# Start-up phase: the first modulation partial sums shared among GpSimd, VectorE and TensorE, and the first projection's weights loaded in two halves

A Trainium2 kernel in raw Bass, reviewed for correctness before it was run.

## The reference

~~~python
import math
import jax
import jax.numpy as jnp
from jax import lax
import numpy as np
D_MODEL = 1024
BATCH = 1
SEQ = 256
DEPTH = 1
HEAD_DIM = D_MODEL // 16
N_FOX_HEADS = 8
N_MOBA_HEADS = 8
FOX_WIDTH = N_FOX_HEADS * HEAD_DIM
MOBA_WIDTH = N_MOBA_HEADS * HEAD_DIM
IN_COLS = 3 * FOX_WIDTH + N_FOX_HEADS + 3 * MOBA_WIDTH + 2 * D_MODEL
Q_BLOCK = 128
MOBA_BLOCK = 256
MOBA_TOPK = 3
MOBA_Q_CHUNK = 32
PEER_HEADS = 8
PEER_N_KEYS = 128
PEER_N_EXPERTS = PEER_N_KEYS * PEER_N_KEYS
PEER_TOPK = 16
PEER_QUERY_DIM = 256
PEER_HALF = PEER_QUERY_DIM // 2
PEER_TOKEN_CHUNK = 128
EPS = 1e-6
NEG = -1e30
kernel_name = "hybrid_fox_moba_peer_adaln_block"
def rms_norm(x, g):
    xf = x.astype(jnp.float32)
    y = xf * lax.rsqrt(jnp.mean(xf * xf, axis=-1, keepdims=True) + EPS)
    return (y * g.astype(jnp.float32)).astype(x.dtype)
def fox_attention(q, k, v, log_f):
    B, H, S, d = q.shape
    F = jnp.cumsum(log_f, axis=-1)
    nq = S // Q_BLOCK
    qb = q.reshape(B, H, nq, Q_BLOCK, d).transpose(2, 0, 1, 3, 4)
    Fq = F.reshape(B, H, nq, Q_BLOCK).transpose(2, 0, 1, 3)
    kpos = jnp.arange(S)
    scale = d ** -0.5
    def block(args):
        qi, Fi, i = args
        s = jnp.einsum('bhqd,bhkd->bhqk', qi, k).astype(jnp.float32) * scale
        s = s + Fi[..., None] - F[:, :, None, :]
        qpos = i * Q_BLOCK + jnp.arange(Q_BLOCK)
        s = jnp.where(kpos[None, :] <= qpos[:, None], s, NEG)
        p = jax.nn.softmax(s, axis=-1).astype(v.dtype)
        return jnp.einsum('bhqk,bhkd->bhqd', p, v)
    out = lax.map(block, (qb, Fq, jnp.arange(nq)))
    return out.transpose(1, 2, 0, 3, 4).reshape(B, H, S, d)
def moba_attention(q, k, v, slopes):
    B, H, S, d = q.shape
    nb = -(-S // MOBA_BLOCK)
    s_pad = nb * MOBA_BLOCK
    pad = ((0, 0), (0, 0), (0, s_pad - S), (0, 0))
    qp, kp, vp = jnp.pad(q, pad), jnp.pad(k, pad), jnp.pad(v, pad)
    kb = kp.reshape(B, H, nb, MOBA_BLOCK, d)
    vb = vp.reshape(B, H, nb, MOBA_BLOCK, d)
    k_mean = jnp.mean(kb.astype(jnp.float32), axis=3)
    n_sel = min(MOBA_TOPK, nb - 1)
    C = MOBA_Q_CHUNK
    nc = s_pad // C
    qc = qp.reshape(B, H, nc, C, d).transpose(2, 0, 1, 3, 4)
    scale = d ** -0.5
    offs = jnp.arange(MOBA_BLOCK)
    b_idx = jnp.arange(B)[:, None, None, None]
    h_idx = jnp.arange(H)[None, :, None, None]
    slope4 = slopes.astype(jnp.float32)[None, :, None, None]
    slope5 = slope4[..., None]
    def chunk(args):
        qi, ci = args
        t0 = ci * C
        bt = t0 // MOBA_BLOCK
        qpos = t0 + jnp.arange(C)
        k_own = lax.dynamic_index_in_dim(kb, bt, axis=2, keepdims=False)
        v_own = lax.dynamic_index_in_dim(vb, bt, axis=2, keepdims=False)
        own_pos = bt * MOBA_BLOCK + offs
        dist_own = (qpos[:, None] - own_pos[None, :]).astype(jnp.float32)
        s_own = jnp.einsum('bhqd,bhkd->bhqk', qi, k_own).astype(jnp.float32) * scale - slope4 * dist_own
        s_own = jnp.where(dist_own >= 0, s_own, NEG)
        if n_sel == 0:
            p = jax.nn.softmax(s_own, axis=-1).astype(v.dtype)
            return jnp.einsum('bhqk,bhkd->bhqd', p, v_own)
        gate = jnp.einsum('bhqd,bhnd->bhqn', qi.astype(jnp.float32), k_mean)
        gate = jnp.where(jnp.arange(nb) < bt, gate, NEG)
        _, sel = lax.top_k(gate, n_sel)
        k_g = kb[b_idx, h_idx, sel]
        v_g = vb[b_idx, h_idx, sel]
        sel_pos = sel[..., None] * MOBA_BLOCK + offs
        dist_sel = (qpos[None, None, :, None, None] - sel_pos).astype(jnp.float32)
        s_sel = jnp.einsum('bhqd,bhqnkd->bhqnk', qi, k_g).astype(jnp.float32) * scale - slope5 * dist_sel
        s_sel = jnp.where((sel < bt)[..., None], s_sel, NEG)
        logits = jnp.concatenate([s_sel.reshape(B, H, C, n_sel * MOBA_BLOCK), s_own], axis=-1)
        p = jax.nn.softmax(logits, axis=-1).astype(v.dtype)
        p_sel = p[..., :n_sel * MOBA_BLOCK].reshape(B, H, C, n_sel, MOBA_BLOCK)
        p_own = p[..., n_sel * MOBA_BLOCK:]
        return (jnp.einsum('bhqnk,bhqnkd->bhqd', p_sel, v_g)
                + jnp.einsum('bhqk,bhkd->bhqd', p_own, v_own))
    out = lax.map(chunk, (qc, jnp.arange(nc)))
    return out.transpose(1, 2, 0, 3, 4).reshape(B, H, s_pad, d)[:, :, :S]
def peer_ffn(h, w_q, sub_keys, u_tab, v_tab):
    B, S, D = h.shape
    T = B * S
    ht = h.reshape(T, D)
    q = (ht @ w_q).reshape(T, PEER_HEADS, 2, PEER_HALF)
    sc = jnp.einsum('thpc,hpnc->thpn', q, sub_keys).astype(jnp.float32)
    s1, i1 = lax.top_k(sc[:, :, 0], PEER_TOPK)
    s2, i2 = lax.top_k(sc[:, :, 1], PEER_TOPK)
    cand = (s1[..., :, None] + s2[..., None, :]).reshape(T, PEER_HEADS, PEER_TOPK * PEER_TOPK)
    cand_id = (i1[..., :, None] * PEER_N_KEYS + i2[..., None, :]).reshape(T, PEER_HEADS, PEER_TOPK * PEER_TOPK)
    top_s, pos = lax.top_k(cand, PEER_TOPK)
    eid = jnp.take_along_axis(cand_id, pos, axis=-1)
    g = jax.nn.softmax(top_s, axis=-1).astype(h.dtype)
    nc = T // PEER_TOKEN_CHUNK
    def chunk(args):
        hc, ec, gc = args
        a = jnp.einsum('cd,chkd->chk', hc, u_tab[ec])
        w = gc * jax.nn.gelu(a)
        return jnp.einsum('chk,chkd->cd', w, v_tab[ec])
    y = lax.map(chunk, (ht.reshape(nc, PEER_TOKEN_CHUNK, D),
                        eid.reshape(nc, PEER_TOKEN_CHUNK, PEER_HEADS, PEER_TOPK),
                        g.reshape(nc, PEER_TOKEN_CHUNK, PEER_HEADS, PEER_TOPK)))
    return y.reshape(B, S, D)
def setup_inputs(seed: int = 0) -> dict:
    key = jax.random.key(seed)
    ks = jax.random.split(key, 20)
    D = D_MODEL
    nrm = lambda k, shape, s: jax.random.normal(k, shape, jnp.float32) * s
    return {
        "x": nrm(ks[0], (BATCH, SEQ, D), 1.0),
        "c": nrm(ks[1], (BATCH, D), 1.0),
        "w_ada": nrm(ks[2], (DEPTH, D, 6 * D), D ** -0.5),
        "b_ada": nrm(ks[3], (DEPTH, 6 * D), 0.02),
        "norm1_g": 1.0 + nrm(ks[4], (DEPTH, D), 0.05),
        "w_in": nrm(ks[5], (DEPTH, D, IN_COLS), D ** -0.5),
        "b_fgate": jnp.linspace(1.0, 4.0, N_FOX_HEADS, dtype=jnp.float32)[None, :] + nrm(ks[6], (DEPTH, N_FOX_HEADS), 0.1),
        "fox_q_g": 1.0 + nrm(ks[7], (DEPTH, HEAD_DIM), 0.05),
        "fox_k_g": 1.0 + nrm(ks[8], (DEPTH, HEAD_DIM), 0.05),
        "moba_q_g": 1.0 + nrm(ks[9], (DEPTH, HEAD_DIM), 0.05),
        "moba_k_g": 1.0 + nrm(ks[10], (DEPTH, HEAD_DIM), 0.05),
        "w_up_fox": nrm(ks[11], (DEPTH, FOX_WIDTH, D), FOX_WIDTH ** -0.5),
        "w_up_moba": nrm(ks[12], (DEPTH, MOBA_WIDTH, D), MOBA_WIDTH ** -0.5),
        "w_out": nrm(ks[13], (DEPTH, D, D), D ** -0.5),
        "norm2_g": 1.0 + nrm(ks[14], (DEPTH, D), 0.05),
        "w_peer_q": nrm(ks[15], (DEPTH, D, PEER_HEADS * PEER_QUERY_DIM), D ** -0.5),
        "peer_sub_keys": nrm(ks[16], (DEPTH, PEER_HEADS, 2, PEER_N_KEYS, PEER_HALF), PEER_HALF ** -0.5),
        "peer_u": nrm(ks[17], (DEPTH, PEER_N_EXPERTS, D), D ** -0.5),
        "peer_v": nrm(ks[18], (DEPTH, PEER_N_EXPERTS, D), (PEER_HEADS * PEER_TOPK) ** -0.5),
    }
def reference(x, c, w_ada, b_ada, norm1_g, w_in, b_fgate, fox_q_g, fox_k_g, moba_q_g, moba_k_g,
              w_up_fox, w_up_moba, w_out, norm2_g, w_peer_q, peer_sub_keys, peer_u, peer_v):
    B, S, D = x.shape
    slopes = 2.0 ** (-8.0 * jnp.arange(1, N_MOBA_HEADS + 1, dtype=jnp.float32) / N_MOBA_HEADS)
    split_at = list(np.cumsum([FOX_WIDTH, FOX_WIDTH, FOX_WIDTH, N_FOX_HEADS,
                               MOBA_WIDTH, MOBA_WIDTH, MOBA_WIDTH, D_MODEL]))
    def heads(t, n_h):
        return t.reshape(B, S, n_h, HEAD_DIM).transpose(0, 2, 1, 3)
    def merge_heads(t):
        return t.transpose(0, 2, 1, 3).reshape(B, S, -1)
    silu_c = jax.nn.silu(c)
    for l in range(DEPTH):
        mod = (silu_c @ w_ada[l] + b_ada[l])[:, None, :]
        shift1, scale1, gate1, shift2, scale2, gate2 = jnp.split(mod, 6, axis=-1)
        h = rms_norm(x, norm1_g[l]) * (1.0 + scale1) + shift1
        z = h @ w_in[l]
        q_a, k_a, v_a, f_a, q_b, k_b, v_b, g_a, g_b = jnp.split(z, split_at, axis=-1)
        q_a = rms_norm(heads(q_a, N_FOX_HEADS), fox_q_g[l])
        k_a = rms_norm(heads(k_a, N_FOX_HEADS), fox_k_g[l])
        log_f = jax.nn.log_sigmoid((f_a + b_fgate[l]).astype(jnp.float32)).transpose(0, 2, 1)
        y_a = merge_heads(fox_attention(q_a, k_a, heads(v_a, N_FOX_HEADS), log_f))
        q_b = rms_norm(heads(q_b, N_MOBA_HEADS), moba_q_g[l])
        k_b = rms_norm(heads(k_b, N_MOBA_HEADS), moba_k_g[l])
        y_b = merge_heads(moba_attention(q_b, k_b, heads(v_b, N_MOBA_HEADS), slopes))
        mixed = jax.nn.sigmoid(g_a) * (y_a @ w_up_fox[l]) + jax.nn.sigmoid(g_b) * (y_b @ w_up_moba[l])
        x = x + gate1 * (mixed @ w_out[l])
        h2 = rms_norm(x, norm2_g[l]) * (1.0 + scale2) + shift2
        x = x + gate2 * peer_ffn(h2, w_peer_q[l], peer_sub_keys[l], peer_u[l], peer_v[l])
    return x
_drawn_inputs = setup_inputs
def setup_inputs(seed=0):
    import zlib
    import numpy as np
    out = dict(_drawn_inputs(seed))
    spreads = {}
    factors = {'b_ada': 3.555,
     'norm1_g': 3.81,
     'fox_q_g': 8.0,
     'fox_k_g': 8.0,
     'moba_q_g': 8.0,
     'moba_k_g': 8.0,
     'norm2_g': 7.963}
    for name, (base, spread) in spreads.items():
        noise = np.random.default_rng([zlib.crc32(name.encode()), seed]).standard_normal(out[name].shape)
        drawn = base * np.exp(spread * noise) if base else spread * noise
        out[name] = jnp.asarray(drawn.astype(out[name].dtype))
    for name, factor in factors.items():
        out[name] = (out[name] * factor).astype(out[name].dtype)
    return out
~~~

## The kernel before

This version passed the check below.

Parts that the change does not touch are left out, as marked.

~~~python
import math
from contextlib import ExitStack
import concourse.bass as bass
from concourse import mybir
F32 = mybir.dt.float32
F32R = mybir.dt.float32r
U32 = mybir.dt.uint32
I32 = mybir.dt.int32
ALU = mybir.AluOpType
ACT = mybir.ActivationFunctionType
AX_X = mybir.AxisListType.X
P = 128
EPS = 1e-6
NEG = -1e30
HD = 64
HEADS = 8
TOPK = 16
LISTS = 2 * HEADS
WIDE = 4
NARROW = 4
NCAND = WIDE * TOPK + (TOPK - WIDE) * NARROW
NW = 4
NHI = 6
NLO = 4
ND = 8
NB = 6
NS = 3
QA, VA, KA, QB, KB, VB = range(6)
QK = (QA, KA, QB, KB)
NZ_QKV = 6
LAG = 2
HEAD_PAIRS = HEADS // 2
LOW_ROW = 32
NZ = 10
NGATE = NZ - NZ_QKV
ADA = 12
ADA_FIRST = 4
ADA_PE = ((5, 6, 7), (5, 6, 7), (5, 6, 7), (3, 6, 7))
PLAIN = 4
MOD_ROW = (0, 2, 1, 4)
ADA_DURING = {QA: 4, KA: 5}
ITEMS = [(t, g, p) for t in range(2) for g in range(2) for p in range(HEAD_PAIRS)]
ALL_STEPS = len(ITEMS) + LAG + 1
ADA_LATE = {3: 6, 6: 7, 10: 8, 14: 9}
GATE2 = (10, 11)
ADA_LATE_FIRST = min(ADA_LATE.values())
ADA_STEP = (3, 3, 3, 2, 3, 2, 2, 2, 2, 2, 2, 2, 2, 3, 2, 2, 2, 2, 7)
GATE_STEP = (2, 2, 2, 2, 2, 3, 3, 2, 2, 1, 1, 2, 1, 1, 1, 2, 2, 1, 0)
PAIRS = TOPK // 2
OUT_PARTS = (((0, 512), (512, 256), (768, 256)), ((0, 512), (512, 512)))
OUT_BLOCKS = [(n, k) for half in range(2) for n in range(2) for k in range(4 * half, 4 * half + 4)]
NO = 6
O_AHEAD = 4
EARLY = 8
ROWS = 2 * HEADS * TOPK
SPLIT = 2
ALONE = 4
Y_PARTS = [[slice(0, 512), slice(512, 1024)], [slice(0, 512), slice(512, 768), slice(768, 1024)]]
LAST_PART = (1, 2)
def y_parts_before(t):
    return sum(len(parts) for parts in Y_PARTS[:t])
GROUPS = [[(0, 1), (1, 1), (2, 2), (4, 2), (6, 2)], [(0, 2), (2, 2), (4, 2), (6, 2)]]
SLOT = {
    "h2T1": 2,
    "queries": ((None, 1, 3, 5, 13, 16, 25, 28), (7, 10, 19, 22, 31, 34, 37, 40)),
    "keys": ((None, 2, 6, 18, 30), (42, 50, 58, 70)),
    "pairs": ((None, 2, 8, 20, 32), (44, 52, 60, 72)),
    "experts": ((None, 3, 10, 22, 34), (46, 54, 62, 74)),
}
NORM2_ROOT = 1
BUFFERS = [("R2a", 0), ("R2b", 0), ("R3a", 0), ("R3b", 0), ("G", 0), ("R0a", 0), ("R0b", 0), ("R1a", 0),
# ... lines 72 to 95 left out
def z_order(tiles):
    items = []
    behind = []
    for c in range(NZ_QKV):
        items += [("z", c, t) for t in range(tiles)]
        if c - 1 in ADA_DURING:
            items.append(("ada", ADA_DURING[c - 1]))
        if c == QA:
            items.append("f")
        if c == KB:
# ... lines 106 to 109 left out
def psum_plan(tiles):
# ... lines 111 to 128 left out
    for t in range(tiles):
        later += [(slot, 1, query_items(t, m)) for m, slot in enumerate(SLOT["queries"][t]) if slot is not None]
    for _, _, keys in sorted(later, key=lambda entry: entry[:2]):
        items += keys
# ... lines 133 to 135 left out
def block_kernel(nc, x, small, b_ada, b_fgate, norm2_g, ada_t, in_t, up_t, out_t, peer_t, keys_t, peer_uv, out):
    T, D = x.shape[1], x.shape[2]
    TILES = T // P
    KD = D // P
    HALF = D // 2
    NG = TILES * HEADS
    GW = HEADS * HD
# ... lines 143 to 146 left out
    assert TILES == 2 and KD == 8 and GW == 512 and NG * TOPK == ROWS
    chunks = [("ada", n) for n in range(ADA_FIRST)]
    chunks += [("z", QA), ("z", VA), ("ada", 4), ("z", KA), ("ada", 5), ("z", QB), ("z", KB), ("z", VB)]
    chunks += [("z", 6), ("ada", 6), ("z", 7), ("ada", 7), ("z", 8), ("ada", 8), ("ada", 9), ("z", 9), ("ada", 10), ("ada", 11)]
    chunks += [("up", 0), ("up", 1), ("out", 0), ("out", 1)]
    chunk_no = {key: n for n, key in enumerate(chunks)}
    assert [chunk_no[key] % NW for key in (("up", 0), ("up", 1), ("out", 0), ("out", 1))] == [2, 3, 0, 1]
    table = plan_buffers()
    with ExitStack() as ctx:
        def sb(name, shape, dt=F32):
            return ctx.enter_context(nc.sbuf_tensor(name, shape, dt))
        def sem(name):
            return ctx.enter_context(nc.semaphore(name))
        ring = sb("ring", [P, NW, KD, 512])
        kz = sb("kz", [P, 2, HEAD_PAIRS, 2, T])
        v_sb = sb("v_sb", [P, TILES, 2, GW])
        with ExitStack() as first:
            def sb_first(name, shape):
                return first.enter_context(nc.sbuf_tensor(name, shape, F32R))
# ... lines 166 to 177 left out
        spare = sb("spare", [P, 2 * D])
        pads = diag[:, 0, 0:(KD + 1) * (2 * ADA_FIRST - 1)].rearrange("p (k c) -> p k c", k=KD + 1)
        mod_rows = diag[0:ADA_FIRST, 4:8, :].rearrange("p a n -> p (a n)")
        x_sb = sb("x_sb", [P, TILES, D])
        gates = sb("gates", [P, TILES, 4, 512])
# ... lines 183 to 188 left out
        qT = x_sb[:].rearrange("p t d -> p (t d)").rearrange("p (g a t) -> p g a t", g=2, t=T)
        tmp = sb("tmp", [P, 2, 512])
        xn_row1 = extra[:, 0:D]
        flat = score[:, 0:2, :, :].rearrange("p i a n -> p (i a n)")
        g2_row = flat[:, 0:D]
        qn = flat.rearrange("p (a n) -> p a n", n=512)
        sums_first = flat.rearrange("p (a n) -> p a n", a=2)
        cand = flat[:, 0:2 * NCAND].rearrange("p (h n) -> p h n", h=2)
        i16f = flat[:, 256:256 + 4 * TOPK].rearrange("p (l k) -> p l k", k=TOPK)
# ... lines 198 to 207 left out
        def ada_sums(n):
            r, h = MOD_ROW[(n - ADA_FIRST) // 2], n % 2
            return rows[:, r, h * HALF:(h + 1) * HALF]
        yT = sb("yT", [P, TILES, 2, 4, P])
# ... lines 212 to 217 left out
        group_no = {(t, n): n + t * len(GROUPS[0]) for t in range(TILES) for n in range(len(GROUPS[t]))}
        silu = sb("silu", [P, KD])
        mod = sb("mod", [P, 16])
        a1 = sb("a1", [P, KD])
# ... lines 222 to 249 left out
        banks = [ctx.enter_context(nc.psum_tensor(f"bank{b}", [P, 512], F32)) for b in range(NB)]
        ps_y = ctx.enter_context(nc.psum_tensor("ps_y", [P, D], F32))
        K_flat = kz[:].rearrange("p g a j t -> p (g a j t)")
        K_rows = K_flat.rearrange("p (s d) -> p s d", d=2 * D)
        K_chunk = K_flat.rearrange("p (k n) -> p k n", n=512)
        ring_rows = ring[:].rearrange("p a k n -> p (a k n)").rearrange("p (s d) -> p s d", d=2 * D)
        places = {"V": v_sb[:].rearrange("p t g n -> p (t g n)"), "E": extra[:],
                  "G": gates[:, 1, :, :].rearrange("p a n -> p (a n)"),
# ... lines 258 to 260 left out
                  "Ka": K_rows[:, 0, :], "Kb": K_rows[:, 1, :]}
        for r in range(NW):
            places[f"R{r}a"] = ring_rows[:, 2 * r, :]
            places[f"R{r}b"] = ring_rows[:, 2 * r + 1, :]
# ... lines 265 to 272 left out
            return (4 * quarter + l % 4) * P
        halves = peer_uv.rearrange("r (a d) -> (r a) d", d=D)
        def blocks_of(place):
            return place.rearrange("p (k n) -> p k n", n=512)
        peer_runs = [[K_chunk], [blocks_of(places["V"]), blocks_of(spare[:])],
                     [blocks_of(extra[:]), blocks_of(yT[:, 0].rearrange("p g b n -> p (g b n)")),
                      blocks_of(fx[:].rearrange("p a n -> p (a n)")),
                      blocks_of(score[:, 2].rearrange("p j n -> p (j n)"))],
                     [blocks_of(sc[:, 12 * P:16 * P]), blocks_of(yT[:, 1].rearrange("p g b n -> p (g b n)")),
                      K_chunk[:, 0:5, :]]]
        peer_from = [[sum(run.shape[1] for run in runs[:r]) for r in range(len(runs) + 1)] for runs in peer_runs]
        def peer_block(m, k):
            return next(run[:, k - first, :] for run, first in zip(peer_runs[m], peer_from[m]) if k < first + run.shape[1])
        s_small = sem("small_loaded")
        s_bf = sem("forget_bias_loaded")
        s_x = sem("x_loaded")
        s_chunk = [sem(f"chunk_landed{n}") for n in range(NW)]
        s_peer = [sem(f"query_weights_landed{n}") for n in range(4)]
        s_keys = sem("sub_keys_landed")
        s_zero = sem("rows_zeroed")
        s_zero_f = sem("forget_rows_zeroed")
        s_zero_k = sem("other_heads_rows_of_keys_zeroed")
        s_bias = sem("ada_bias_rows_loaded")
        s_acc = sem("ada_partials_ready")
        s_ada_half = sem("first_half_of_chunk_landed")
        s_summed = sem("ada_partials_summed")
        s_mod_rows = sem("first_modulation_rows_copied")
        s_mod_cols = sem("first_modulation_columns_ready")
        s_a1 = sem("norm1_factors_ready")
        s_gate = sem("gate_product_ready")
        s_gz = sem("gate_logits_ready")
        s_sigmoid = sem("gate_ready")
        s_const = sem("constants_ready")
        s_pool = sem("pool_step")
        s_dve = sem("dve_step")
        s_item = sem("psum_item_ready")
        s_bank = [sem(f"bank_read{b}") for b in range(NB)]
        s_sig = sem("sigmoid_c_ready")
        s_silu = sem("silu_ready")
        s_wf_hi = sem("forget_weights_hi_ready")
        s_wf_lo = sem("forget_weights_lo_ready")
        s_sq = sem("squares_ready")
        s_var = sem("variance_ready")
        s_root = sem("root_ready")
        s_xn = sem("row_ready_for_transpose")
        s_fneg = sem("minus_abs_f_ready")
        s_fexp = sem("exp_f_ready")
        s_fone = sem("one_plus_exp_ready")
        s_fln = sem("log_ready")
        s_F = sem("F_ready")
# ... lines 323 to 375 left out
        def await_read(eng, key):
            if key in turned_no:
                eng.wait_ge(s_turned_read, turned_no[key] + 1)
            else:
                eng.wait_ge(s_bank[plan[key] % NB], plan[key] // NB + 1)
        def await_chunk_read(eng, n):
            what, m = chunks[n]
            if what == "ada" and m < ADA_FIRST:
                eng.wait_ge(s_summed, m + 1)
            elif what == "ada":
                eng.wait_ge(s_acc, m + 1)
            elif m == QA:
                await_item(eng, ("z", QA, TILES - 1))
            else:
                eng.wait_ge(s_w_lo, (m + 1) * KD - PLAIN)
# ... lines 391 to 412 left out
            return [n // KD * TILES + t for n in gate_blocks(u) if n % KD == KD - 1 for t in range(TILES)]
        block = ctx.enter_context(nc.Block())
        @block.sync
        def _(sp):
            def chunk(n):
                what, m = chunks[n]
                if n >= NW:
                    await_chunk_read(sp, n - NW)
                dst = ring[:, n % NW, :, :]
                src = {"ada": ada_t, "z": in_t, "up": up_t, "out": out_t}[what][m]
                sp.dma_start(dst, src).then_inc(s_chunk[n % NW], 16)
            def peer_run(m, r):
                first, last = peer_from[m][r:r + 2]
                sp.dma_start(peer_runs[m][r], peer_t[m, :, first:last, :]).then_inc(s_peer[m], 16)
            sp.dma_start(sm[:], small).then_inc(s_small, 16)
            sp.dma_start(x_sb[:], x[0].rearrange("(t p) d -> p t d", p=P)).then_inc(s_x, 16)
            for n in range(ADA_FIRST - 1):
                chunk(n)
            n, part = ADA_FIRST - 1, KD // 2
            sp.dma_start(ring[:, n, 0:part, :], ada_t[n, :, 0:part, :]).then_inc(s_ada_half, 16)
            sp.dma_start(ring[:, n, part:KD, :], ada_t[n, :, part:KD, :]).then_inc(s_chunk[n], 16)
            sp.wait_ge(s_zero, 2)
            for r, at in zip(MOD_ROW, (2, 3, 4, 5)):
                sp.dma_start(rows[0:1, r, :], b_ada[0:1, at * D:(at + 1) * D]).then_inc(s_bias, 16)
            for n in range(ADA_FIRST, len(chunks) - 1):
                chunk(n)
            await_item(sp, ("PT",) + ITEMS[-1])
            sp.dma_start(g2_row, norm2_g[0].partition_broadcast(P)).then_inc(s_g2, 16)
            chunk(len(chunks) - 1)
            await_item(sp, ("S", 1, 1, HEAD_PAIRS - 1))
            sp.dma_start(x_sb[:], x[0].rearrange("(t p) d -> p t d", p=P)).then_inc(s_x, 16)
            peer_run(0, 0)
            await_item(sp, ("y", 1, 1, HEAD_PAIRS - 1))
            for r in range(2):
                peer_run(1, r)
            await_item(sp, ("up", 0, 1, 1))
            for r in range(1, 4):
                peer_run(2, r)
            await_item(sp, ("o", 0, len(OUT_PARTS[0]) - 1))
            sp.dma_start(skT[:], keys_t).then_inc(s_keys, 16)
            peer_run(2, 0)
            peer_run(3, 0)
            await_item(sp, ("up", 1, 1, 1))
            peer_run(3, 1)
            await_item(sp, ("qp", 1, 1))
            peer_run(3, 2)
            for t in range(TILES):
                for n, cut in enumerate(Y_PARTS[t]):
                    if (t, n) != LAST_PART:
                        sp.wait_ge(s_yrow, y_parts_before(t) + n + 1)
                        sp.dma_start(out[0, t * P:(t + 1) * P, cut], x_sb[:, t, cut]).then_inc(s_stored, 16)
            sp.wait_ge(s_stored, 16 * y_parts_before(TILES))
        @block.gpsimd
        def _(pool):
# ... lines 467 to 469 left out
            pool.affine_select(out=ident[:], in_=ident[:], compare_op=ALU.not_equal, fill=1.0, base=0,
                               pattern=[[-1, P]], channel_multiplier=1).then_inc(s_const, 1)
            for n in (slice(0, 3), slice(4, 5)):
                pool.memset(rows[:, n, :], 0.0).then_inc(s_zero, 1)
            pool.memset(mask[:], 0.0).then_inc(s_pool, 1)
            pool.memset(sel[:].bitcast(F32), 0.0).then_inc(s_pool, 1)
            pool.iota(dist_i, pattern=[[-1, T]], base=P, channel_multiplier=1).then_inc(s_pool, 1)
            pool.iota(iota_i[:], pattern=[[1, TOPK]], base=0, channel_multiplier=0).then_inc(s_pool, 1)
            pool.wait_ge(s_pool, 6)
            pool.memset(fx[:], 0.0).then_inc(s_zero_f, 1)
            pool.memset(F_parts[:].bitcast(F32), 0.0).then_inc(s_zero_f, 1)
            pool.wait_ge(s_zero_f, 2)
            pool.affine_select(out=mask[:], in_=mask[:], compare_op=ALU.is_ge, fill=-NEG, base=P,
                               pattern=[[-1, T]], channel_multiplier=1).then_inc(s_const, 1)
            pool.affine_select(out=sel[:], in_=sel[:], compare_op=ALU.not_equal, fill=1.0, base=0,
                               pattern=[[-1, HEADS], [0, P]], channel_multiplier=1).then_inc(s_pool, 1)
            pool.wait_ge(s_pool, 7)
            pool.affine_select(out=sel[:], in_=sel[:], compare_op=ALU.not_equal, fill=1.0, base=-LOW_ROW,
                               pattern=[[-1, HEADS], [0, P]], channel_multiplier=1).then_inc(s_const, 1)
            pool.tensor_copy(dist[:], dist_i).then_inc(s_pool, 1)
            pool.tensor_copy(iota_f[:], iota_i[:]).then_inc(s_const, 1)
            pool.wait_ge(s_pool, 8)
            pool.affine_select(out=dist[:], in_=dist[:], compare_op=ALU.is_ge, fill=-NEG, base=P,
                               pattern=[[-1, T]], channel_multiplier=1).then_inc(s_const, 1)
            for n in range(ROWS):
                name, fills, held = table[n]
                if held is None:
                    await_first_use(pool, name)
                else:
                    pool.wait_ge(s_added, held + 1)
                if n == 0:
                    pool.wait_ge(s_eid, 1)
                elif n == EARLY:
                    pool.wait_ge(s_eid, 2)
                elif n % TOPK == 0:
                    pool.wait_ge(s_eid, n // TOPK + 2)
                if n >= ROWS - SPLIT:
                    late = n - ROWS + SPLIT
                    pool.wait_ge(s_late_id, 2)
                    pool.indirect_dma_start(
                        u_row(n), None, halves,
                        bass.IndirectOffsetOnAxis(ap=late_id[:, 0, late:late + 1], axis=0)).then_inc(s_uv[name], 16)
                    continue
                pool.indirect_dma_start(
                    uv_row(n), None, peer_uv,
                    bass.IndirectOffsetOnAxis(ap=eid[:, n:n + 1], axis=0)).then_inc(s_uv[name], 16)
            for late in range(SPLIT):
                pool.indirect_dma_start(
                    v_row(ROWS - SPLIT + late), None, halves,
                    bass.IndirectOffsetOnAxis(ap=late_id[:, 1, late:late + 1], axis=0)).then_inc(s_late_v[late], 16)
        @block.vector
        def _(dve):
# ... lines 522 to 537 left out
            def partials(first, last):
                for j in range(first, last):
                    n, k = j // KD, j % KD
                    acc = ada_sums(n)
                    no = chunk_no["ada", n]
                    w = ring[:, no % NW, k, :]
                    if k == 0:
                        dve.wait_ge(s_chunk[no % NW], 16 * (no // NW + 1))
                    ins = dve.scalar_tensor_tensor(out=acc, in0=w, scalar=silu[:, k:k + 1], in1=acc,
                                                   op0=ALU.mult, op1=ALU.add)
                    if k < KD - 1:
                        link(ins)
                    else:
                        ins.then_inc(s_acc, 1)
            def low_parts(first, last):
                for j in range(first, min(last, NZ * KD)):
                    n, k = j // KD, j % KD
                    dve.wait_ge(s_w_hi, j + 1 - PLAIN)
                    if j >= PLAIN + NLO:
                        await_block(dve, j - NLO)
                    w = ring[:, chunk_no["z", n] % NW, k, :]
                    dve.tensor_tensor(w_lo[:, j % NLO, :], w, w_hi[:, j % NHI, :].bitcast(F32),
                                      ALU.subtract).then_inc(s_w_lo, 1)
            def partials_first(n):
                acc = sums_first[:, n % 2, :]
                dve.wait_ge(s_ada_half if n == ADA_FIRST - 1 else s_chunk[n], 16)
                if n >= 2:
                    dve.wait_ge(s_summed, n - 1)
                ins = dve.tensor_scalar(acc, ring[:, n, 0, :], silu[:, 0:1], None, ALU.mult)
                for k in range(1, KD):
                    if k in ADA_PE[n]:
                        continue
                    link(ins)
                    if n == ADA_FIRST - 1 and k >= KD // 2:
                        dve.wait_ge(s_chunk[n], 16)
                    ins = dve.scalar_tensor_tensor(out=acc, in0=ring[:, n, k, :], scalar=silu[:, k:k + 1],
                                                   in1=acc, op0=ALU.mult, op1=ALU.add)
                ins.then_inc(s_acc, 1)
            middle = slice(ADA_FIRST - 1, ADA_FIRST)
            link(dve.memset(pads, 0.0))
            link(dve.memset(pads[:, KD, middle], 1.0))
            dve.wait_ge(s_small, 16)
            dve.wait_ge(s_sig, 1)
            dve.tensor_tensor(silu[:], silu[:], cols[:, 0:KD], ALU.mult).then_inc(s_silu, 1)
            dve.wait_ge(s_silu, 1)
            dve.tensor_copy(pads[:, 0:KD, middle], silu[:].unsqueeze(2)).then_inc(s_silu, 1)
            dve.wait_ge(s_wf_hi, 1)
            dve.tensor_tensor(wf_lo[:], wf, wf_hi[:].bitcast(F32), ALU.subtract).then_inc(s_wf_lo, 1)
            for n in (0, 2):
                link(dve.tensor_scalar(gain[:, n:n + 1], gain[:, n:n + 1], -HD ** -0.5, None, ALU.mult))
            dve.wait_ge(s_sq, TILES)
            inverse_root(D, TILES)
            for t in range(TILES):
                dve.tensor_scalar(xn_row1 if t else wide, x_sb[:, t, :], nrm[:, 0, t:t + 1], None,
                                  ALU.mult).then_inc(s_xn, 1)
            for n in range(ADA_FIRST):
                partials_first(n)
            dve.wait_ge(s_mod_cols, 1)
            link(dve.tensor_tensor(mod[:].rearrange("p (n m) -> p n m", m=4),
                                   ps_y[:, 512:512 + 4 * ADA_FIRST].rearrange("p (m n) -> p n m", n=ADA_FIRST),
                                   cols[:, 24:24 + 4 * ADA_FIRST].rearrange("p (n m) -> p n m", m=4), ALU.add))
            dve.scalar_tensor_tensor(out=a1[:], in0=mod[:, 8:16], scalar=1.0, in1=cols[:, 8:16],
                                     op0=ALU.add, op1=ALU.mult).then_inc(s_a1, 1)
# ... lines 601 to 616 left out
            def forget_logits():
                dve.wait_ge(s_bf, 16)
                dve.wait_ge(s_zero_f, 2)
                await_item(dve, "f")
                read(dve.tensor_scalar(xs, bank("f")[0:HEADS, 0:T], bf[:, 0:1], None, ALU.add), "f")
                await_read(dve, "f")
                link(dve.scalar_tensor_tensor(out=a, in0=xs, scalar=-1.0, in1=xs, op0=ALU.mult, op1=ALU.min))
                dve.tensor_scalar(xs, xs, 0.0, None, ALU.min).then_inc(s_fneg, 1)
                dve.wait_ge(s_fneg, 1)
            def forget_plus_one():
                dve.wait_ge(s_fexp, 1)
                dve.tensor_scalar(b, b, 1.0, None, ALU.add).then_inc(s_fone, 1)
            def forget_sums():
                dve.wait_ge(s_fln, 1)
# ... lines 631 to 637 left out
            def norm_piece(c_, piece):
                first = QK.index(c_) * TILES
                if piece < TILES:
                    t = piece
                    dve.wait_ge(s_sq, TILES + first + t + 1)
                    link(dve.tensor_reduce(ss[:, t * HEADS:(t + 1) * HEADS],
                                           tmp[:, t, :].rearrange("p (h d) -> p h d", d=HD), AX_X, ALU.add))
                elif piece == TILES:
                    inverse_root(HD, TILES * HEADS)
# ... lines 647 to 659 left out
            for c_ in range(NZ_QKV):
                if c_ == QA:
                    h_low()
                    low_parts(PLAIN, KD)
# ... lines 664 to 724 left out
            def up(t, c_, g):
                key = ("up", t, c_, g)
                cut = wide[:, c_ * 512:(c_ + 1) * 512]
                to = tmp[:, 0, :] if g else cut
                await_item(dve, key)
                dve.wait_ge(s_sigmoid, 4 * t + 2 * c_ + g + 1)
# ... lines 731 to 737 left out
            def low_out(first, last):
                for i in range(first, last):
                    n, k = OUT_BLOCKS[i]
                    dve.wait_ge(s_o_hi, i + 1)
                    dve.tensor_tensor(out_lo(i), ring[:, chunk_no["out", n] % NW, k, :], out_hi(i).bitcast(F32),
                                      ALU.subtract).then_inc(s_o_lo, 1)
            def low_mix(h):
# ... lines 745 to 749 left out
            def out_sum(t, q):
                key = ("o", t, q)
                cut = out_columns(t, q)
                width = OUT_PARTS[t][q][1]
                product = tmp[:, q % 2, 0:width]
                await_item(dve, key)
                dve.wait_ge(s_x, 32)
# ... lines 757 to 763 left out
            def norm2(t, late=()):
# ... lines 765 to 769 left out
                dve.tensor_scalar(v, ss[:, 0:1], 1.0 / D, EPS, ALU.mult, ALU.add).then_inc(s_var, 1)
                for part in late[:1]:
                    gained(t, part)
                dve.wait_ge(s_root, roots[0])
                link(dve.reciprocal(r, q))
# ... lines 775 to 777 left out
                for h in range(2):
                    cut = slice(h * HALF, (h + 1) * HALF)
                    if h == 1:
                        for part in late[1:]:
                            gained(t, part)
                    dve.scalar_tensor_tensor(out=h2[:, t, cut], in0=h2[:, t, cut], scalar=nrm[:, 0, 0:1],
                                             in1=rows[:, 2, cut], op0=ALU.mult, op1=ALU.add).then_inc(s_h2, 1)
# ... lines 785 to 802 left out
            def choose_first():
# ... lines 804 to 816 left out
                link(dve.max_index(pos[:, 0:EARLY], tv[:, 0, 0:EARLY], sums8))
                link(dve.tensor_scalar(pw[:, 0:EARLY], pos[:, 0:EARLY], 3, None, ALU.logical_shift_right))
                link(dve.tensor_scalar(pw[:, EARLY:2 * EARLY], pos[:, 0:EARLY], EARLY - 1, None, ALU.bitwise_and))
                place = tmp[:, 1, 0:2 * EARLY * EARLY]
# ... lines 821 to 954 left out
        def _(act):
# ... lines 956 to 961 left out
            act.wait_ge(s_small, 16)
            act.activation(silu[:], cols[:, 0:KD], ACT.Sigmoid).then_inc(s_sig, 1)
            act.activation(wf_hi[:], wf, ACT.Copy).then_inc(s_wf_hi, 1)
            act.wait_ge(s_pool, 1)
# ... lines 966 to 972 left out
            act.activation(kz[:].rearrange("p g a j t -> p (g a j) t"),
                           fx[:, 0, :].unsqueeze(1).to_broadcast([P, 4 * HEAD_PAIRS, T]), ACT.Copy).then_inc(s_zero_k, 1)
            act.wait_ge(s_summed, ADA_FIRST)
            act.activation(mod_rows, ps_y[0:ADA_FIRST, 0:512], ACT.Copy).then_inc(s_mod_rows, 1)
            act.wait_ge(s_a1, 1)
            for k in range(KD):
# ... lines 979 to 991 left out
            def round_weights(first, last):
                for j in range(first, min(last, NZ * KD)):
                    n, k = j // KD, j % KD
                    no = chunk_no["z", n]
                    if k == 0 or j == PLAIN:
                        act.wait_ge(s_chunk[no % NW], 16 * (no // NW + 1))
                    if j >= PLAIN + NHI:
                        await_block(act, j - NHI)
                    act.activation(w_hi[:, j % NHI, :], ring[:, no % NW, k, :], ACT.Copy).then_inc(s_w_hi, 1)
            def forget_exp():
                act.wait_ge(s_fneg, 1)
# ... lines 1003 to 1030 left out
            for c_ in range(NZ_QKV):
# ... lines 1032 to 1047 left out
                for t in range(TILES):
                    key = ("z", c_, t)
                    await_item(act, key)
                    if c_ in QK:
                        if qk >= 2:
                            await_read(act, qk_items[qk - 2])
                        act.activation(tmp[:, qk % 2, :], bank(key)[:], ACT.Square).then_inc(s_sq, 1)
                        qk += 1
                    else:
# ... lines 1057 to 1188 left out
            for t in range(TILES):
                for m, slot in enumerate(SLOT["queries"][t]):
                    if slot is not None:
                        lay(behind, slot, lambda t=t, m=m: queries(t, m))
            def run(slot):
                for stage in behind.get(slot, ()):
                    stage()
            def round_out(first, last):
                for i in range(first, last):
                    n, k = OUT_BLOCKS[i]
                    no = chunk_no["out", n]
                    act.wait_ge(s_chunk[no % NW], 16 * (no // NW + 1))
                    if i >= NO:
                        act.wait_ge(s_o_used, i - NO + 1)
                    act.activation(out_hi(i), ring[:, no % NW, k, :], ACT.Copy).then_inc(s_o_hi, 1)
            def high_mix(h):
                key = ("mixT", 0, h)
# ... lines 1206 to 1235 left out
        def _(pe):
# ... lines 1237 to 1241 left out
            def done(ins):
                return ins.then_inc(s_item, 1)
            def chunk(key):
                n = chunk_no[key]
                pe.wait_ge(s_chunk[n % NW], 16 * (n // NW + 1))
                return ring[:, n % NW, :, :]
            def turn(key, srcs):
                b = fill(key)
# ... lines 1250 to 1255 left out
            def ada_first(n):
                to = ps_y[0:ADA_FIRST, 0:512]
                mine = slice(ADA_FIRST - 1 - n, 2 * ADA_FIRST - 1 - n)
                pe.wait_ge(s_ada_half if n == ADA_FIRST - 1 else s_chunk[n], 16)
                for k in ADA_PE[n]:
                    if n == ADA_FIRST - 1 and k >= KD // 2:
                        pe.wait_ge(s_chunk[n], 16)
                    pe.matmul(to, pads[:, k, mine], ring[:, n, k, :], start=(n == 0 and k == ADA_PE[0][0]), stop=False)
                pe.wait_ge(s_acc, n + 1)
                pe.matmul(to, pads[:, KD, mine], sums_first[:, n % 2, :], start=False,
                          stop=(n == ADA_FIRST - 1)).then_inc(s_summed, 1)
            pe.wait_ge(s_const, 1)
            pe.wait_ge(s_silu, 2)
            for t in range(TILES):
                pe.wait_ge(s_xn, t + 1)
                row = xn_row1 if t else wide
                for h in range(2):
                    turn(("xT", t, h), [row[:, (4 * h + j) * P:(4 * h + j + 1) * P] for j in range(4)])
            for n in range(ADA_FIRST):
                ada_first(n)
            pe.wait_ge(s_mod_rows, 1)
            for m in range(4):
                ins = pe.transpose(ps_y[:, 512 + ADA_FIRST * m:512 + ADA_FIRST * (m + 1)],
                                   mod_rows[:, m * P:(m + 1) * P], ident[0:ADA_FIRST, 0:ADA_FIRST])
            ins.then_inc(s_mod_cols, 1)
            def h_ready(t, k):
# ... lines 1282 to 1310 left out
            for key in z_order(TILES):
                if key == "f":
                    b = fill(key)
                    pe.wait_ge(s_wf_lo, 1)
                    for k in range(KD):
                        pe.matmul(b[0:HEADS, 0:T], wf_hi[:, k, :], hT_hi[:, k, :], start=(k == 0), stop=False)
                        pe.matmul(b[0:HEADS, 0:T], wf_hi[:, k, :], hT_lo[:, k, :], start=False, stop=False)
                        ins = pe.matmul(b[0:HEADS, 0:T], wf_lo[:, k, :], hT_hi[:, k, :], start=False, stop=(k == KD - 1))
                    done(ins)
                elif key == "Fcol":
                    pe.wait_ge(s_F, 1)
                    b = fill(key)
                    for t in range(TILES):
                        ins = pe.transpose(b[:, t * HEADS:(t + 1) * HEADS], fx[0:HEADS, 1, t * P:(t + 1) * P],
                                           ident[0:HEADS, 0:HEADS])
                    done(ins)
                elif key[0] == "ada":
                    ada_row(key[1])
                elif key[0] == "z":
                    c_, t = key[1:]
                    if t:
                        continue
                    spots = [fill(("z", c_, t))[:] for t in range(TILES)]
                    if c_ == QA:
                        w = chunk(("z", c_))
                        for k in range(PLAIN):
                            for t in range(TILES):
                                h_ready(t, k)
                                pe.matmul(spots[t], hT[:, k, t * P:(t + 1) * P], w[:, k, :], start=(k == 0), stop=False)
                    for k in range(0 if c_ else PLAIN, KD):
                        if c_ - 1 in QK and k == KD - 1:
                            turn_qk(c_ - 1)
                        fast_block(c_ * KD + k, spots, s_item)
            def gate_block(n):
                j = NZ_QKV * KD + n
                if n == 0:
                    pe.wait_ge(s_turned_read, len(turned_no))
                elif n % KD == 0:
                    pe.wait_ge(s_gz, n // KD * TILES)
                fast_block(j, [ps_y[:, t * 512:(t + 1) * 512] for t in range(TILES)], s_gate)
            def between(u):
                if u in ADA_LATE:
                    ada_row(ADA_LATE[u])
                for j in gate_blocks(u):
                    gate_block(j)
            pe.wait_ge(s_const, 5)
            pe.wait_ge(s_zero_k, 1)
            def attention():
                for u in range(ALL_STEPS):
                    if u < len(ITEMS):
                        t, g, p = ITEMS[u]
                        nk = (t + 1) * P
                        if t == 0 and p == 0:
                            for n in range(TILES):
                                await_read(pe, ("qkT", (QA, QB)[g], n))
                                await_read(pe, ("qkT", (KA, KB)[g], n))
                                await_read(pe, ("z", (VA, VB)[g], n))
# ... lines 1368 to 1401 left out
            def up(t, c_, g):
                await_read(pe, ("y", t, 0, 3))
                await_read(pe, ("y", t, 1, 3))
                w = chunk(("up", g)).rearrange("p (k a) n -> p k (a n)", a=2)
                b = fill(("up", t, c_, g))
                for k in range(4):
# ... lines 1408 to 1436 left out
            def out_part(q):
                w = chunk(("out", q))
                key = ("o", 1, q)
                b = fill(key)
# ... lines 1441 to 1472 left out
            for t in range(TILES):
                for m, slot in enumerate(SLOT["queries"][t]):
                    if slot is not None:
                        lay(behind, slot, lambda t=t, m=m: queries(t, m))
            def add_rows(pair):
# ... lines 1478 to 1521 left out
_INS = ["x", "small", "b_ada", "b_fgate", "norm2_g", "ada_t", "in_t", "up_t", "out_t", "peer_t", "keys_t", "peer_uv"]
def kernel(**inputs):
# ... lines 1524 to 1538 left out
    gains = np.stack([np.tile(a[name][0], 2) for name in ("fox_q_g", "fox_k_g", "moba_q_g", "moba_k_g")], axis=1)
    data = {
# ... lines 1541 to 1546 left out
        "ada_t": tiled(a["w_ada"][0], 512),
        "in_t": tiled(w_z, 512),
        "up_t": np.concatenate([tiled(a[name][0], 1024) for name in ("w_up_fox", "w_up_moba")]),
        "out_t": tiled(a["w_out"][0], 512),
# ... lines 1551 to 1554 left out
    for name in _INS:
        v = np.ascontiguousarray(data[name])
        arrays[f"in_{name}"] = v
        args.append(nc.dram_tensor(f"in_{name}", v.shape, mybir.dt.from_np(v.dtype), kind="ExternalInput").ap())
    out = nc.dram_tensor("out_y", inputs["x"].shape, F32, kind="ExternalOutput").ap()
# ... lines 1560 to 1563 left out
~~~

## The change

The change shortens the start of the kernel, where the first four modulation chunks gate everything else. GpSimd, idle once the constants are built, takes weight blocks 0 and 1 of each chunk. VectorE continues the same accumulator from block 2, and TensorE keeps fewer blocks. The first projection's weights arrive as two DMAs, so TensorE can begin its four plain blocks once the first half has landed.

~~~diff
--- before.py
+++ after.py
@@ -34,9 +34,11 @@
 NZ = 10
 NGATE = NZ - NZ_QKV
 ADA = 12
 ADA_FIRST = 4
-ADA_PE = ((5, 6, 7), (5, 6, 7), (5, 6, 7), (3, 6, 7))
+ADA_PE = ((6, 7), (6, 7), (5, 6, 7), (6, 7))
+ADA_POOL = 2
+BEGIN_STEPS = 3
 PLAIN = 4
 MOD_ROW = (0, 2, 1, 4)
 ADA_DURING = {QA: 4, KA: 5}
 ITEMS = [(t, g, p) for t in range(2) for g in range(2) for p in range(HEAD_PAIRS)]
@@ -293,9 +295,11 @@
         s_zero_f = sem("forget_rows_zeroed")
         s_zero_k = sem("other_heads_rows_of_keys_zeroed")
         s_bias = sem("ada_bias_rows_loaded")
         s_acc = sem("ada_partials_ready")
+        s_begun = sem("ada_partials_begun")
         s_ada_half = sem("first_half_of_chunk_landed")
+        s_qa_half = sem("first_half_of_first_projection_landed")
         s_summed = sem("ada_partials_summed")
         s_mod_rows = sem("first_modulation_rows_copied")
         s_mod_cols = sem("first_modulation_columns_ready")
         s_a1 = sem("norm1_factors_ready")
@@ -433,9 +437,13 @@
             sp.dma_start(ring[:, n, part:KD, :], ada_t[n, :, part:KD, :]).then_inc(s_chunk[n], 16)
             sp.wait_ge(s_zero, 2)
             for r, at in zip(MOD_ROW, (2, 3, 4, 5)):
                 sp.dma_start(rows[0:1, r, :], b_ada[0:1, at * D:(at + 1) * D]).then_inc(s_bias, 16)
-            for n in range(ADA_FIRST, len(chunks) - 1):
+            n = chunk_no["z", QA]
+            await_chunk_read(sp, n - NW)
+            sp.dma_start(ring[:, n % NW, 0:part, :], in_t[QA, :, 0:part, :]).then_inc(s_qa_half, 16)
+            sp.dma_start(ring[:, n % NW, part:KD, :], in_t[QA, :, part:KD, :]).then_inc(s_chunk[n % NW], 16)
+            for n in range(n + 1, len(chunks) - 1):
                 chunk(n)
             await_item(sp, ("PT",) + ITEMS[-1])
             sp.dma_start(g2_row, norm2_g[0].partition_broadcast(P)).then_inc(s_g2, 16)
             chunk(len(chunks) - 1)
@@ -490,8 +498,18 @@
             pool.tensor_copy(iota_f[:], iota_i[:]).then_inc(s_const, 1)
             pool.wait_ge(s_pool, 8)
             pool.affine_select(out=dist[:], in_=dist[:], compare_op=ALU.is_ge, fill=-NEG, base=P,
                                pattern=[[-1, T]], channel_multiplier=1).then_inc(s_const, 1)
+            pool.wait_ge(s_silu, 1)
+            for n in range(ADA_FIRST):
+                acc = sums_first[:, n % 2, :]
+                pool.wait_ge(s_ada_half if n == ADA_FIRST - 1 else s_chunk[n], 16)
+                if n >= 2:
+                    pool.wait_ge(s_summed, n - 1)
+                pool.tensor_scalar(acc, ring[:, n, 0, :], silu[:, 0:1], None, ALU.mult).then_inc(s_begun, 1)
+                pool.tensor_scalar(tmp[:, 0, :], ring[:, n, 1, :], silu[:, 1:2], None, ALU.mult).then_inc(s_begun, 1)
+                pool.wait_ge(s_begun, BEGIN_STEPS * n + 2)
+                pool.tensor_tensor(acc, acc, tmp[:, 0, :], ALU.add).then_inc(s_begun, 1)
             for n in range(ROWS):
                 name, fills, held = table[n]
                 if held is None:
                     await_first_use(pool, name)
@@ -559,16 +577,15 @@
                     dve.tensor_tensor(w_lo[:, j % NLO, :], w, w_hi[:, j % NHI, :].bitcast(F32),
                                       ALU.subtract).then_inc(s_w_lo, 1)
             def partials_first(n):
                 acc = sums_first[:, n % 2, :]
-                dve.wait_ge(s_ada_half if n == ADA_FIRST - 1 else s_chunk[n], 16)
-                if n >= 2:
-                    dve.wait_ge(s_summed, n - 1)
-                ins = dve.tensor_scalar(acc, ring[:, n, 0, :], silu[:, 0:1], None, ALU.mult)
-                for k in range(1, KD):
+                dve.wait_ge(s_begun, BEGIN_STEPS * (n + 1))
+                ins = None
+                for k in range(ADA_POOL, KD):
                     if k in ADA_PE[n]:
                         continue
-                    link(ins)
+                    if ins is not None:
+                        link(ins)
                     if n == ADA_FIRST - 1 and k >= KD // 2:
                         dve.wait_ge(s_chunk[n], 16)
                     ins = dve.scalar_tensor_tensor(out=acc, in0=ring[:, n, k, :], scalar=silu[:, k:k + 1],
                                                    in1=acc, op0=ALU.mult, op1=ALU.add)
@@ -1331,9 +1348,10 @@
                     if t:
                         continue
                     spots = [fill(("z", c_, t))[:] for t in range(TILES)]
                     if c_ == QA:
-                        w = chunk(("z", c_))
+                        pe.wait_ge(s_qa_half, 16)
+                        w = ring[:, chunk_no["z", c_] % NW, :, :]
                         for k in range(PLAIN):
                             for t in range(TILES):
                                 h_ready(t, k)
                                 pe.matmul(spots[t], hT[:, k, t * P:(t + 1) * P], w[:, k, :], start=(k == 0), stop=False)
~~~

## The check

The check is the build for the chip, then a run in the instruction-level simulator with its race detector on. The run must end, and the outputs must be finite and agree with the reference within bounds. The ways it can end:

A. it passes
B. a data race: two accesses to the same memory (SBUF, PSUM or DRAM) that nothing orders, a PSUM bank conflict among them
C. a semaphore race: a wait that different increments can meet, or an increment or clear that is not ordered with a wait and can change what the wait sees
D. deadlock or hang: instructions wait on each other for ever, whether the build finds the cycle, the simulator stops, or the run times out
E. NaN or inf turns up in an output or on the way
F. wrong values: finite, but they differ from the reference by more than the check allows
G. a read of memory that was never written or still holds another tile's data, or an access out of bounds
H. the build refuses the kernel: no space, an operand or instruction that the hardware rules do not allow, or a check of the builder such as low-precision accumulation
I. the chip stops the program with an error

## The review, before the run

**Accumulator `sums_first[:, n % 2, :]`.** GpSimd writes it first, VectorE extends it, and TensorE reads it.
- GpSimd adds 3 to `s_begun` per trip: 3, 6, 9, 12. VectorE waits for `BEGIN_STEPS * (n + 1)`, the same values.
- GpSimd's own wait for `3n + 2` is 2, 5, 8, 11. That is every increment issued so far, so both products are complete before the add reads them.
- Slot reuse at n = 2 and 3 waits for `s_summed` >= 1 and 2. Those are TensorE's matmuls on trips 0 and 1, the last readers. Safe.

**Coverage of blocks.** Trips 0, 1 and 3: GpSimd {0,1}, VectorE {2,3,4,5}, TensorE {6,7}. Trip 2: GpSimd {0,1}, VectorE {2,3,4}, TensorE {5,6,7}. Each block is used once. `start` falls on n = 0, k = 6, the first matmul issued into that bank.

**Ring reads in the modulation phase.** VectorE no longer waits on `s_chunk[n]` itself for n < 3, but GpSimd did before incrementing `s_begun`, so the order is transitive. On trip 3, blocks 0 to 3 are covered by `s_ada_half`. VectorE waits on `s_chunk[3]` for k = 4 and 5, and TensorE for 6 and 7. A refill waits for `s_summed`, which follows `s_acc`, which follows `s_begun`; GpSimd's reads are therefore included.

**`silu`.** GpSimd waits for `s_silu` >= 1, the increment on the product itself.

**First projection in halves.** `part` is 4, equal to `PLAIN`.
- TensorE's plain blocks 0 to 3 wait for `s_qa_half`.
- ScalarE's rounding starts at j = `PLAIN` (the `j + 1 - PLAIN` counts agree) and waits for `s_chunk[0]` >= 32. The second half alone brings the count there, from 16. VectorE follows through `s_w_hi`.
- Chunk 8 overwrites slot 0 only after `("z", QA, TILES - 1)`, which depends on both halves.
- The loop resumes at chunk 5, so none is skipped or repeated.

**Scratch `tmp[:, 0, :]`, the place deserving least trust.** Within a trip, the write and the read are separated by the `3n + 2` wait. Across trips, trip n's second `tensor_scalar` overwrites `tmp` with no wait for trip n-1's `tensor_tensor`, which reads it. At n = 1 the needed value would be 3, and nothing waits for it. At n >= 2, `s_summed` >= n-1 covers only trips up to n-2.

This is a write after a read on one in-order engine, over the same partitions. Each Q7 core finishes its share of one instruction before starting the next, and always owns the same 16 partitions (the Trainium skill, "GPSIMD Engine Reference"). The hazard described there is a read of another core's write, which does not occur here. The order therefore holds physically. A detector demanding a semaphore even for same-engine anti-dependences would flag it, and `product = tmp[:, q % 2, 0:width]` in `out_sum` hints at such caution.

**Other users of these buffers.** The next writer of `tmp` in the code shown is ScalarE's `Square`, after `("z", QA, t)`. That item follows `s_summed` = 4 and so all of GpSimd's trips. GpSimd is no longer ordered after `s_sq`, as VectorE was when it began the sums. If the opening squares in the omitted lines dumped their output into `score`, that would race. No shown alias suggests it.

**Deadlock.** GpSimd issues the constants others need, including `s_const` up to 5 and `s_zero_f`, before the new waits. The chain `s_summed`, `s_begun`, `s_acc` only moves forward by trip. No cycle.

**Legality and numerics.** All operands are SBUF fp32, with a `[P, 1]` scalar and no PSUM access from GpSimd. The summation is fp32 in a slightly different grouping, a rounding-level change. Top-k ties are the only sensitive consumer.

Chances: A 52, B 37, C 2, D 2, E 1, F 3, G 1, H 2, I 0.

Forecast: A

## The result

The version failed with a data race.

~~~text
RaceCondition: Single-core race (core 0)
WRITE(tmp) without proper synchronization with prior op READ(tmp) which is Pool instruction #25, but this WRITE is only synchronized with Pool instructions through #24.
Prior Instruction I-177 :  PL TensorTensor wait:S[ada_partials_begun]>=2 out=[dt.float32@score_set:[[1536, 128], [1, 512]]] in=[dt.float32@score_set:[[1536, 128], [1, 512]], dt.float32@tmp_set:[[1024, 128], [1, 512]]] op=AluOpType.add  update:S[ada_partials_begun]++1
Current Instruction I-180 :  PL TensorScalarPtr out=[dt.float32@tmp_set:[[1024, 128], [1, 512]]] in=[dt.float32@ring_set+4608:[[16384, 128], [1, 512]], dt.float32@silu_set+1:[[8, 128], [1, 1]]] op0=AluOpType.mult reverse0=False op1=AluOpType.bypass reverse1=False apply_transpose=False is_tensor_scalar_addr=False is_scalar_tensor_tensor=False is_tensor_tensor_scan=False negate_second_output=False  update:S[ada_partials_begun]++1
~~~

## The repair

A later version passed the same check. Against the failing version:

~~~diff
--- before.py
+++ after.py
@@ -500,18 +500,20 @@
             pool.affine_select(out=dist[:], in_=dist[:], compare_op=ALU.is_ge, fill=-NEG, base=P,
                                pattern=[[-1, T]], channel_multiplier=1).then_inc(s_const, 1)
             pool.wait_ge(s_silu, 1)
             for n in range(ADA_FIRST):
                 acc = sums_first[:, n % 2, :]
                 pool.wait_ge(s_ada_half if n == ADA_FIRST - 1 else s_chunk[n], 16)
                 if n >= 2:
                     pool.wait_ge(s_summed, n - 1)
                 pool.tensor_scalar(acc, ring[:, n, 0, :], silu[:, 0:1], None, ALU.mult).then_inc(s_begun, 1)
+                if n:
+                    pool.wait_ge(s_begun, BEGIN_STEPS * n)
                 pool.tensor_scalar(tmp[:, 0, :], ring[:, n, 1, :], silu[:, 1:2], None, ALU.mult).then_inc(s_begun, 1)
                 pool.wait_ge(s_begun, BEGIN_STEPS * n + 2)
                 pool.tensor_tensor(acc, acc, tmp[:, 0, :], ALU.add).then_inc(s_begun, 1)
             for n in range(ROWS):
                 name, fills, held = table[n]
                 if held is None:
                     await_first_use(pool, name)
                 else:
                     pool.wait_ge(s_added, held + 1)
~~~

## Why

The failing lines are GpSimd's three-instruction trip. Its second product goes to one fixed scratch, and the add then reads it:

`pool.tensor_scalar(tmp[:, 0, :], ring[:, n, 1, :], silu[:, 1:2], None, ALU.mult).then_inc(s_begun, 1)`
`pool.wait_ge(s_begun, BEGIN_STEPS * n + 2)`
`pool.tensor_tensor(acc, acc, tmp[:, 0, :], ALU.add).then_inc(s_begun, 1)`

The accumulator alternates between two slots with `n % 2`. The scratch does not alternate, so every trip after the first overwrites what the previous trip's add reads.

The message can be placed by counting.
- The prior instruction waits for `ada_partials_begun` >= 2. `BEGIN_STEPS * n + 2` is 2 only at n = 0, so it is trip 0's add.
- The current instruction reads `ring_set+4608` and `silu_set+1`. One ring slot is KD * 512 = 4096 elements and one block is 512, so 4608 is slot 1, block 1. It is trip 1's write of `tmp`.

The last wait GpSimd made on its own work was for 2, in trip 0. That proves the two products of trip 0 finished, but not the add that follows them. This fits "only synchronized with Pool instructions through #24" when the add is #25. In trip 1 the only new wait before the write is on `s_chunk[1]`, which says nothing about the add. The detector therefore sees a write after a read with no semaphore between.

By the same count trips 2 and 3 have the same hole, although the run stopped at the first. At n = 2, `s_summed` >= 1 leads back through `s_acc` to `s_begun` >= 3, which covers trip 0's add; trip 1's add needs 6. At n = 3, `s_summed` >= 2 leads back to 6, and 9 is needed. These two trips were not run to a message.

The repair adds only this:

`if n:`
`pool.wait_ge(s_begun, BEGIN_STEPS * n)`

It waits for 3, 6 and 9 before the write of `tmp`. Trip 0 needs no wait, because no earlier trip read the scratch. The first product, into `acc`, stays ahead of the wait, because it touches a different buffer from the one in dispute, and its own slot reuse is covered by `s_summed`.

One detail of the count matters. When the wait is made, trip n's first product has also been issued and adds 1. Arithmetically 3n could be met by 3n - 1 earlier increments plus that one. The wait proves the add complete only if GpSimd's instructions complete in order. The checker accepted this. A wait for `BEGIN_STEPS * n + 1` would count every increment issued so far and need no such assumption (not run).

The added wait makes the order explicit, and since the repaired version passed the whole check, nothing else in the change stood in its way. The halved load of the first projection, `s_qa_half`, the new `ADA_PE` split and VectorE's wait for `BEGIN_STEPS * (n + 1)` are the same before and after the repair and have nothing to do with the fault. How much time the wait costs is not shown.

## On a chip

Probably only the checker objects. The Trainium skill's "GPSIMD Engine Reference" says each Q7 core owns the same 16 partitions in every instruction and starts the next one when its share of the last is finished, so the add's reads of `tmp` should come before the same core's overwrite, with a whole product between them. That is an inference from the page; no chip run is shown.

## The review in hindsight

The review found the very spot. It named `tmp[:, 0, :]` as the place of least trust, said "At n = 1 the needed value would be 3, and nothing waits for it", and counted that `s_summed` at n >= 2 reaches only trips up to n-2. It then chose A, at 52 against 37 for B.

The step that went wrong is "The order therefore holds physically. A detector demanding a semaphore even for same-engine anti-dependences would flag it". The first sentence answers whether the chip would go wrong. The check includes a race detector, and the second sentence left its rule as a hypothesis, then let the first decide.

The code gave evidence on that rule. GpSimd already waits on its own semaphore between dependent instructions, for example `pool.wait_ge(s_pool, 7)` between the two selects on `sel`, and `pool.wait_ge(s_begun, BEGIN_STEPS * n + 2)` inside this same loop. Apart from the disputed write of `tmp` itself, queue order on this engine is nowhere treated as enough in the lines shown for a dependence between two of its instructions. Those are dependences through written data, so they do not settle the write-after-read case alone, but they point to B as the safer choice.

The other closings, on slots, block coverage, `silu` and the two halves, agree with the repaired version passing.

## What to carry to other kernels

When a loop on one engine reuses a single scratch, count the wait that orders each trip's write after the previous trip's last read, and not only the wait between write and read inside a trip. The race detector asked for a semaphore here even between two instructions of the same engine, so on GpSimd program order does not close the suspicion. When the accumulator beside it is double-buffered, check the scratch separately, because the accumulator's waits can lag one trip behind what the scratch needs.
